# One step of a hybrid RWKV, LRU and memory-attention layer

A Trainium2 kernel in Tile, and a series of changes to it. Each change is traced through the code, then its result is given.

The kernel normalises the prompt and sample tokens, then runs a stream of projection units whose `use` callbacks consume PSUM results while phase code for attention, RWKV and the LRU is traced between `st.go` and `st.until` calls. Large matmuls use operands split into a high and a low F32R part; per-phase pools hold SBUF tiles by tag, `ps` gives four one-bank PSUM tiles and `psj` two two-bank ones. In the LRU, `conv`, `gates` and `scan` handle eight channel blocks of 128, with `scan` filling `ohl`, `lo_st` and the recurrence through `tensor_tensor_scan`. The three branch outputs are merged and projected by `final`. Semaphores and slot waits are generated from tile accesses, so data dependencies and the order of first writes within a tag decide what can run.

## The kernel

This version passes the check below. Parts that the changes do not touch are left out, as marked.

~~~python
import math
from contextlib import ExitStack
import concourse.bass as bass
import concourse.tile as tile
from concourse import mybir
from concourse._compat import with_exitstack
from concourse.masks import make_identity
F32 = mybir.dt.float32
F32R = mybir.dt.float32r
I32 = mybir.dt.int32
AF = mybir.ActivationFunctionType
ALU = mybir.AluOpType
AX = mybir.AxisListType
PSUM = bass.MemoryType.PSUM
DRAM = bass.MemoryType.DRAM
P = 128
D = 1024
KC = 8
TP = 512
NB = 8
NS = 8
N = TP + NB * NS
HN = N // 2
C = 64
NCH = N // C
HD = 64
NM = 256
XH = 4
XD = 256
NORM_EPS = 1e-6
GN_EPS = 64e-5
L2_EPS = 1e-12
LDC = -0.5 * math.exp(-0.5)
C_U = 0
C_ZA = 3200
C_XB = 4224
C_ZB = 5248
C_Q = 6272
C_ZC = 7296
C_G = 8320
class Kern:
    def __init__(self, ctx, tc, ins, outs):
# ... lines 43 to 45 left out
        self.cst = ctx.enter_context(tc.tile_pool(name="cst", bufs=1, reuse_waits="tile"))
        self.wp = ctx.enter_context(tc.tile_pool(name="wp", bufs=2, reuse_waits="tile"))
        self.psj = ctx.enter_context(tc.tile_pool(name="psj", bufs=2, space=PSUM))
        self.ps = ctx.enter_context(tc.tile_pool(name="ps", bufs=4, space=PSUM))
        self.dq = 0
    def dma(self, out, in_):
        self.nc.sync.dma_start(out, in_)
    def psb(self, name):
        return self.ps.tile([P, 512], F32, tag="ps1", name=name)
    def ps2(self, name):
        return self.psj.tile([P, 1024], F32, tag="psj", name=name)
    def rsqrt(self, pool, y, x, pn, n):
        nc = self.nc
        t = pool.tile([P, n], F32, tag=f"rsq{n}", name="rsq")
# ... lines 60 to 67 left out
    def constants(self):
        nc, cst = self.nc, self.cst
        self.ident = cst.tile([P, P], F32, name="ident")
        make_identity(nc, self.ident)
        self.maskc = cst.tile([P, P], F32, name="maskc")
        self.masks = cst.tile([P, P], F32, name="masks")
        with self.tc.tile_pool(name="ctmp", bufs=1, reuse_waits="tile") as tp:
            mb = tp.tile([P, P], F32, name="mb")
# ... lines 76 to 83 left out
            bm = tp.tile([P, 2, 8, 8], F32, name="bm")
            bm2 = tp.tile([P, 2, 8, 8], F32, name="bm2")
# ... lines 86 to 95 left out
            self.bmask = cst.tile([P, 8], F32, name="bmask")
            nc.gpsimd.tensor_copy(self.bmask, bm[:, 0, :, 0])
        self.bm4 = cst.tile([P, 4, 32], F32, name="bm4")
# ... lines 99 to 101 left out
        self.bones = cst.tile([P, P], F32R, name="bones")
# ... lines 103 to 105 left out
        self.bones2 = cst.tile([P, 2], F32, name="bones2")
# ... lines 107 to 109 left out
        self.smask = cst.tile([P, N], F32, name="smask")
# ... lines 111 to 113 left out
    def params(self, tp):
# ... lines 115 to 130 left out
        self.par = cst.tile([P, nt * P], F32, name="par")
        rows = [16] + [min(P, pos - t * P) for t in range(1, nt)]
        raws = [tp.tile([P, P], F32, name=f"praw{t}") for t in range(nt)]
# ... lines 134 to 146 left out
        par = self.par
        def pv(nm, j=0, n=1):
            return par[:, off[nm] + j:off[nm] + j + n]
        self.pv = pv
        fetch(0)
        self.fetch = lambda: [fetch(t) for t in range(1, nt)]
    def derived(self):
        nc, cst, pv = self.nc, self.cst, self.pv
        def der(nm, n):
            return cst.tile([P, n], F32, name=nm)
# ... lines 157 to 166 left out
    def softplus(self):
        nc, pv = self.nc, self.pv
        self.c4 = self.cst.tile([P, 8], F32, name="c4")
        t1 = self.cst.tile([P, 8], F32, name="sp1")
# ... lines 171 to 176 left out
    def norm_load(self, tp, src, rows):
        nc = self.nc
        nt = len(src)
        ss = tp.tile([P, nt], F32, name="ss")
        nc.vector.memset(ss, 1.0)
        xs = []
        for t in range(nt):
            x = tp.tile([P, D], F32, name=f"x{t}")
# ... lines 185 to 187 left out
    def norm_scale(self, tp, xs, ss, rows):
        nc = self.nc
        nt = len(xs)
        rs = tp.tile([P, nt], F32, name="rs")
        for t in range(nt):
            junk = tp.tile([P, D], F32, tag="junk", name="junk", bufs=1)
# ... lines 194 to 211 left out
    def weight(self, w, c0):
        nc = self.nc
        raw = self.wp.tile([P, KC, P], F32, tag="wraw", name="wraw")
        self.dma(raw, w[:, c0:c0 + P].rearrange("(k p) c -> p k c", p=P))
        hi = self.wp.tile([P, KC, P], F32R, tag="whi", name="whi")
        lo = self.wp.tile([P, KC, P], F32R, tag="wlo", name="wlo")
# ... lines 218 to 220 left out
    def rows_out(self, src, dsts):
        nc = self.nc
        for c0, n, parts in dsts:
            pt = self.psb("ro")
            nc.tensor.transpose(pt[:n, :P], src[:, c0:c0 + n], self.ident)
            rb = self.cst.tile([P, P], F32, tag="rowbuf", name="rowbuf", bufs=2)
            nc.scalar.copy(rb[:n, :], pt[:n, :P])
            for r0, m, d in parts:
                self.dma(d, rb[r0:r0 + m, :])
class Unit:
    def __init__(self, w, c0, x, use, label):
        self.w, self.c0, self.x, self.use, self.label = w, c0, x, use, label
        self.wt = None
class Stream:
# ... lines 235 to 240 left out
    def add(self, *units):
        self.first.extend(units)
    def add_fill(self, *units):
        self.fill.extend(units)
    def pick(self):
        if self.first:
            return self.first.pop(0)
        return self.fill.pop(0) if self.fill else None
    def load(self, u):
        if u is not None and u.wt is None:
            u.wt = self.K.weight(u.w, u.c0)
    def step(self):
        K = self.K
# ... lines 254 to 280 left out
        return True
    def go(self, n):
        for _ in range(n):
            if not self.step():
                return
    def until(self, label):
        while label not in self.done:
            assert self.step(), label
def token_ext(t, halo, n=NS):
    pr = t[:, 0:halo + TP]
    sm = t[:, halo + TP:halo + TP + NB * (halo + n)].rearrange("p (b s) -> p b s", s=halo + n)
    return pr, sm
def smp(t):
    return t[:, TP:N].rearrange("p (b s) -> p b s", s=NS)
XE = 3 + TP + NB * (3 + NS)
def spill_units(K, pool):
    nc, w = K.nc, K.i["w_in"][0]
    x = (K.xh, K.xl)
    def tile_():
        return pool.tile([P, XE], F32, tag="flt", name="flt", bufs=2)
    def gate(dst):
        def use(ps):
            t = tile_()[:, 0:N]
            nc.scalar.activation(t, ps, AF.Tanh, scale=0.5)
            K.dma(dst, t)
        return use
    def silu2(dst, src=None):
        def use(ps):
            t = tile_()[:, 0:N]
            nc.scalar.activation(t, ps, AF.Tanh, scale=0.5)
            nc.vector.scalar_tensor_tensor(t, t, 1.0, ps, op0=ALU.add, op1=ALU.mult)
            if src is not None:
                o = tile_()[:, 0:N]
                K.dma(o, src)
                nc.vector.scalar_tensor_tensor(t, t, 0.5, o, op0=ALU.mult, op1=ALU.mult)
            K.dma(dst, t)
        return use
    def conv_in(j):
        def use(ps):
            sc = K.par[:, K.off["state_conv"]:K.off["state_conv"] + 192].rearrange("p (b r j) -> p b r j", b=8, r=3)
            t = tile_()
            xp, xs = token_ext(t, 3)
            nc.gpsimd.memset(xp[:, 0:3], 0.0)
            nc.gpsimd.tensor_copy(xs[:, :, 0:3], sc[:, :, :, j])
            nc.scalar.copy(xp[:, 3:], ps[:, 0:TP])
            nc.scalar.copy(xs[:, :, 3:], smp(ps))
            K.dma(K.xbd[j], t)
# ... lines 328 to 333 left out
def branch_units(K, pool, b, w, oh, ol, place, out=None):
    nc = K.nc
    def mk(j):
        def use(pb):
            t = pool.tile([P, N], F32, tag="gtt", name="gtt", bufs=2)
            K.dma(t, K.gd[b, j])
            m = K.merged[:, j, :]
            if place == "first":
                nc.vector.scalar_tensor_tensor(m, t, 1.0, pb, op0=ALU.add, op1=ALU.mult)
                return
            nc.vector.scalar_tensor_tensor(t, t, 1.0, pb, op0=ALU.add, op1=ALU.mult)
            if place == "mid":
                nc.gpsimd.tensor_add(m, m, t)
            else:
                nc.vector.tensor_add(t, t, m)
                split(nc, out[0][:, j, :], out[1][:, j, :], t, 0.5)
        return Unit(w, P * j, (oh, ol), use, f"br{b}{j}")
    return [mk(j) for j in range(KC)]
def load_split(K, pool, src, oh, ol):
    nc = K.nc
    for k in range(KC):
        t = pool.tile([P, N], F32, tag="oxl", name="oxl", bufs=3)
        K.dma(t, src[k])
        split(nc, oh[:, k, :], ol[:, k, :], t)
def lru_phase(K, o2, then):
    nc, tc, i, pv = K.nc, K.tc, K.i, K.pv
    st = K.st
    lo_st = K.cst.tile([P, 9, 8], F32, name="lru_st")
    cv_st = K.cst.tile([P, 9, 3, 8], F32, name="conv_st")
    with tc.tile_pool(name="lru", bufs=2, reuse_waits="tile") as lp, tc.tile_pool(name="lruc", bufs=1, reuse_waits="tile") as lc:
        wbd = []
        for q, nm in enumerate(("w_rg_a", "w_rg_x")):
            w = lc.tile([P, KC, P], F32, name=f"wbd{q}")
            nc.gpsimd.memset(w, 0.0)
            src = i[nm][0].rearrange("(j two) i o -> two i j o", two=2)
            for h in range(2):
                nc.scalar.dma_start(w[64 * h:64 * h + 64, :, 64 * h:64 * h + 64], src[h])
            wbd.append(w)
        AE = TP + NB * 9
        ohl = []
        sl = K.par[:, K.off["state_lru"]:K.off["state_lru"] + 64].rearrange("p (b j) -> p b j", j=8)
        xcs, keep, args = {}, {}, {}
        def conv(j):
            xe = lp.tile([P, XE], F32, tag="xe", name="xe")
            xp, xs = token_ext(xe, 3)
            K.dma(xe, K.xbd[j])
            nc.gpsimd.tensor_copy(cv_st[:, 0, :, j], xp[:, TP:TP + 3])
            nc.gpsimd.tensor_copy(cv_st[:, 1:9, :, j], xs[:, :, NS:NS + 3])
            t = lp.tile([P, XE], F32, tag="cva", name="cva")
            M = XE - 3
            cw = [pv("conv_w", r * 8 + j) for r in range(4)]
            nc.scalar.activation(t[:, :M], xe[:, 0:M], AF.Identity, scale=cw[0], bias=pv("conv_b", j))
            for r in (1, 2):
                nc.vector.scalar_tensor_tensor(t[:, :M], xe[:, r:r + M], cw[r], t[:, :M], op0=ALU.mult, op1=ALU.add)
            xc = lp.tile([P, N], F32, tag="xc", name="xc")
            nc.vector.scalar_tensor_tensor(xc[:, 0:TP], xe[:, 3:3 + TP], cw[3], t[:, 0:TP], op0=ALU.mult, op1=ALU.add)
            ts = t[:, 515:515 + 88].rearrange("p (b s) -> p b s", s=11)[:, :, 0:8]
            nc.vector.scalar_tensor_tensor(smp(xc), xs[:, :, 3:], cw[3], ts, op0=ALU.mult, op1=ALU.add)
            xcs[j] = xc
        def gates(j):
            ar = args[j] = lp.tile([P, N], F32, tag="args", name="args", bufs=4)
            xc = xcs[j]
            gs = []
            for q, bh in enumerate((K.bah, K.bxh)):
                g = lp.tile([P, N], F32, tag=f"g{q}", name=f"g{q}")
                for s in range(2):
                    pg = K.psb(f"pg{q}")[:, 0:HN]
                    cs = slice(HN * s, HN * s + HN)
                    nc.tensor.matmul(pg, wbd[q][:, j, :], xc[:, cs], start=True, stop=True)
                    nc.scalar.activation(g[:, cs], pg, AF.Tanh, bias=bh[:, j:j + 1], scale=0.5)
                gs.append(g)
            gr, gi = gs
            c4 = K.c4[:, j:j + 1]
            nc.vector.tensor_scalar(gr, gr, c4, c4, op0=ALU.mult, op1=ALU.add)
            ae = lp.tile([P, AE], F32, tag="ae", name="ae", bufs=4)
            ap_, as_ = token_ext(ae, 0, 9)
            nc.gpsimd.memset(as_[:, :, 0:1], 0.0)
            nc.scalar.activation(ap_, gr[:, 0:TP], AF.Exp)
            nc.scalar.activation(as_[:, :, 1:9], smp(gr), AF.Exp)
            th = lp.tile([P, AE], F32, tag="th", name="th")[:, 0:N]
            nc.scalar.activation(th, gr, AF.Tanh, scale=-1.0)
            nc.scalar.activation(gr, gr, AF.Exp, scale=2.0)
            nc.vector.scalar_tensor_tensor(ar, gr, 1.0, th, op0=ALU.add, op1=ALU.mult)
            gx = lp.tile([P, N], F32, tag="gx", name="gx", bufs=4)
            nc.vector.scalar_tensor_tensor(gx, gi, 1.0, xc, op0=ALU.add, op1=ALU.mult)
            keep[j] = (ae, gx)
        def scan(j):
            ar = args[j]
            ae, gx = keep[j]
            z2 = lp.tile([P, N], F32, tag="z2", name="z2")
            K.dma(z2, K.zbd[j])
            be = lp.tile([P, AE], F32, tag="th", name="be")
            bp_, bs_ = token_ext(be, 0, 9)
            nc.gpsimd.tensor_copy(bs_[:, :, 0:1], sl[:, :, j:j + 1])
            nc.gpsimd.tensor_mul(bp_, ar[:, 0:TP], gx[:, 0:TP])
            nc.gpsimd.tensor_mul(bs_[:, :, 1:9], smp(ar), smp(gx))
            he = lp.tile([P, XE], F32, tag="cva", name="he")[:, 0:AE]
            nc.vector.tensor_tensor_scan(he, ae, be, 0.0, op0=ALU.mult, op1=ALU.add)
            hp_, hs_ = token_ext(he, 0, 9)
            nc.gpsimd.tensor_copy(lo_st[:, 0, j:j + 1], hp_[:, TP - 1:TP])
            nc.gpsimd.tensor_copy(lo_st[:, 1:9, j:j + 1], hs_[:, :, 8:9])
            o = lp.tile([P, N], F32, tag="g0", name="lo")
            nc.vector.scalar_tensor_tensor(o[:, 0:TP], hp_, 0.5, z2[:, 0:TP], op0=ALU.mult, op1=ALU.mult)
            nc.vector.scalar_tensor_tensor(smp(o), hs_[:, :, 1:9], 0.5, smp(z2), op0=ALU.mult, op1=ALU.mult)
            split(nc, ohl[0][:, j, :], ohl[1][:, j, :], o)
        def roots(j0):
            for j in range(j0, j0 + 4):
                nc.scalar.activation(args[j], args[j], AF.Sqrt, scale=0.25)
        for j in range(4):
            conv(j)
            st.go(6)
            gates(j)
            if j == 0:
                then()
            st.go(6)
        st.until("br27")
        ohl = [o2.tile([P, KC, N], F32R, tag=tag, name=tag) for tag in ("oh", "ol")]
        roots(0)
        for j in range(4, KC):
            conv(j)
            st.go(3)
            scan(j - 4)
            st.go(3)
            gates(j)
            st.go(3)
        roots(4)
        for j in range(4, KC):
            scan(j)
            st.go(6)
    lf = lo_st.rearrange("p a b -> p (a b)")
    K.rows_out(lf, [(0, 72, [(0, 8, K.o["lru_p"].rearrange("a b (j c) -> (a b j) c", c=P)),
                             (8, 64, K.o["lru_s"].rearrange("a b (j c) -> (a b j) c", c=P))])])
    cf = cv_st.rearrange("p a r b -> p (a r b)")
    cs = K.o["conv_s"].rearrange("a b r (j c) -> (a b r j) c", c=P)
    K.rows_out(cf, [(0, 120, [(0, 24, K.o["conv_p"].rearrange("a b r (j c) -> (a b r j) c", c=P)), (24, 96, cs[0:96])]),
                    (120, 96, [(0, 96, cs[96:192])])])
    return ohl
def split(nc, hi, lo, src, scale=None):
    if scale is None:
        nc.scalar.copy(hi, src)
        nc.vector.tensor_sub(lo, src, hi.bitcast(F32))
    else:
        nc.scalar.activation(hi, src, AF.Copy, scale=scale)
        nc.vector.scalar_tensor_tensor(lo, src, scale, hi.bitcast(F32), op0=ALU.mult, op1=ALU.subtract)
def memory(K, mh, ml, pool):
    nc, i = K.nc, K.i
    w = i["w_mem_kv"][0]
    nats = {}
    kh, kl = (pool.tile([P, KC, NM], F32R, name=n) for n in ("kh", "kl"))
    vh, vl = (pool.tile([P, 2, D], F32R, name=n) for n in ("vh", "vl"))
    def mk(cb):
        def use(ps):
            kv, c4 = cb // 8, cb % 4
            sb = pool.tile([P, NM], F32, tag="mkv", name="mkv", bufs=2)
            nc.vector.tensor_copy(sb, ps)
            if kv == 0:
                split(nc, kh[:, cb, :], kl[:, cb, :], sb)
            if c4 == 0:
                for mt in range(2):
                    nats[mt] = K.psb("kvn")
            for mt in range(2):
                nc.tensor.transpose(nats[mt][:, P * c4:P * c4 + P], sb[:, P * mt:P * mt + P], K.ident)
            if c4 == 3:
                cc = 512 * (cb % 8 // 4)
                dst = K.o["mem_k_p" if kv == 0 else "mem_v_p"][0, 0].rearrange("m h d -> m (h d)")
                for mt in range(2):
                    nat = pool.tile([P, 512], F32, tag="nat", name="nat", bufs=2)
                    nc.scalar.copy(nat, nats[mt])
                    K.dma(dst[mt * P:(mt + 1) * P, cc:cc + 512], nat)
                    if kv == 1:
                        split(nc, vh[:, mt, cc:cc + 512], vl[:, mt, cc:cc + 512], nat)
        return Unit(w, P * cb, (mh, ml), use, f"kv{cb}")
    return [mk(cb) for cb in range(16)], (kh, kl, vh, vl)
def softmax(K, pool, ps, bufs):
    nc = K.nc
    SC = XD ** -0.5
    mx = pool.tile([P, 4], F32, tag="mx", name="mx", bufs=4)
    nc.vector.tensor_reduce(mx[:, 0:1], ps, axis=AX.X, op=ALU.max)
    nc.vector.tensor_scalar(mx[:, 1:2], mx[:, 0:1], -SC, None, op0=ALU.mult)
    pr = pool.tile([P, NM], F32, tag="pr", name="pr", bufs=bufs)
    nc.scalar.activation(pr, ps, AF.Exp, bias=mx[:, 1:2], scale=SC, accum_out=mx[:, 2:3])
    nc.vector.reciprocal(mx[:, 3:4], mx[:, 2:3])
    nc.vector.tensor_scalar(pr, pr, mx[:, 3:4], None, op0=ALU.mult)
    return pr
def attention(K, xa, xp, kv, v_units, more):
    nc, i, st = K.nc, K.i, K.st
    kh, kl, vh, vl = kv
    qs = xa.tile([P, KC, NB * NS], F32, name="qs")
    qf = xa.tile([P, KC, TP], F32, name="qf")
    prs, pT = {}, {}
    def q_unit(j):
        def use(ps):
            nc.scalar.copy(qs[:, j, :], ps[:, TP:N])
            nc.scalar.copy(qf[:, j, :], ps[:, 0:TP])
        return Unit(i["w_in"][0], C_Q + P * j, (K.xh, K.xl), use, f"q{j}")
    def p_scores(h, n):
        qh, ql = (xp.tile([P, 2, TP], F32R, tag=t, name=t) for t in ("qh", "ql"))
        split(nc, qh, ql, qf[:, 2 * h:2 * h + 2, :])
        prs[h] = []
        for tt in range(4):
            ps = K.psb(f"s{h}{tt}")
            for dc in range(2):
                for q, (a, b) in enumerate(((qh, kh), (qh, kl), (ql, kh))):
                    nc.tensor.matmul(ps[:, :NM], a[:, dc, tt * P:(tt + 1) * P], b[:, 2 * h + dc, :],
                                     start=(dc == 0 and q == 0), stop=(dc == 1 and q == 2))
            prs[h].append(softmax(K, xp, ps[:, :NM], 4))
            st.go(n)
    def p_trans(h):
        pth = xp.tile([P, 2, TP], F32R, tag="pth", name="pth")
        ptl = xp.tile([P, 2, TP], F32R, tag="ptl", name="ptl")
        for mt in range(2):
            pt = K.psb(f"pt{h}{mt}")
            for tt in range(4):
                nc.tensor.transpose(pt[:, tt * P:(tt + 1) * P], prs[h][tt][:, mt * P:(mt + 1) * P], K.ident)
            split(nc, pth[:, mt, :], ptl[:, mt, :], pt)
        pT[h] = (pth, ptl)
    def p_out(h):
        pth, ptl = pT[h]
        for dc in range(2):
            po = K.psb(f"o{h}{dc}")
            cc = XD * h + P * dc
            for mt in range(2):
                for q, (a, b) in enumerate(((vh, pth), (vh, ptl), (vl, pth))):
                    nc.tensor.matmul(po, a[:, mt, cc:cc + P], b[:, mt, :],
                                     start=(mt == 0 and q == 0), stop=(mt == 1 and q == 2))
            ob = xp.tile([P, TP], F32, tag="ob", name="ob")
            nc.scalar.copy(ob, po)
            K.dma(K.ocd[2 * h + dc, :, 0:TP], ob)
    psS, psO, pts, qz = {}, {}, {}, {}
    def expand(eng, out, src, n):
        eng.tensor_mul(out, src.unsqueeze(2).to_broadcast([P, n, 4, 32]), K.bm4.unsqueeze(1).to_broadcast([P, n, 4, 32]))
    def rows(src, b, mt):
        t = xp.tile([P, D], F32, tag="kn", name="kn", bufs=3)
        K.dma(t, i[src][0, b, P * mt:P * mt + P].rearrange("p h d -> p (h d)"))
        return t
    def s_keys(g, b):
        if b == 0:
            qz[g] = xp.tile([P, KC, 4, 32], F32, tag="qz", name="qz")
            expand(nc.gpsimd, qz[g], qs[:, :, 32 * g:32 * g + 32], KC)
            psS[g] = K.psb(f"sS{g}")
        kt = xp.tile([P, KC, NM], F32, tag="kt", name="kt", bufs=2)
        for mt in range(2):
            kn = rows("cache_mem_k", 4 * g + b, mt)
            for c in range(2):
                pt = K.psb("skt")
                for u in range(4):
                    nc.tensor.transpose(pt[:, u * P:(u + 1) * P], kn[:, (4 * c + u) * P:(4 * c + u + 1) * P], K.ident)
                dst = kt[:, 4 * c:4 * c + 4, P * mt:P * mt + P]
                src = pt.rearrange("p (a b) -> p a b", b=P)
                if c == 0:
                    nc.scalar.copy(dst, src)
                else:
                    nc.vector.tensor_copy(dst, src)
        for dc in range(2):
            for h in range(XH):
                nc.tensor.matmul(psS[g][32 * h:32 * h + 32, :NM], qz[g][:, 2 * h + dc, b, :], kt[:, 2 * h + dc, :],
                                 start=(b == 0 and dc == 0), stop=(b == 3 and dc == 1), tile_position=(0, 32 * h))
    def s_soft(g):
        pr = softmax(K, xp, psS[g][:, :NM], 4)
        st.go(2)
        pt = K.psb("spt")
        for mt in range(2):
            nc.tensor.transpose(pt[:, mt * P:(mt + 1) * P], pr[:, mt * P:(mt + 1) * P], K.ident)
        pts[g] = xp.tile([P, 2 * XH, 4, 32], F32, tag="pts", name="pts")
        for mt in range(2):
            expand(nc.vector, pts[g][:, XH * mt:XH * mt + XH], pt[:, mt * P:(mt + 1) * P].rearrange("p (h c) -> p h c", c=32), XH)
    def s_values(g, b):
        if b == 0:
            psO[g] = K.psb(f"sO{g}")
        for mt in range(2):
            vn = rows("cache_mem_v", 4 * g + b, mt)
            for h in range(XH):
                nc.tensor.matmul(psO[g][32 * h:32 * h + 32, :XD], pts[g][:, XH * mt + h, b, :], vn[:, XD * h:XD * h + XD],
                                 start=(b == 0 and mt == 0), stop=(b == 3 and mt == 1), tile_position=(0, 32 * h))
    def s_out(g):
        on = xp.tile([P, XD], F32, tag="on", name="on")
        nc.scalar.copy(on, psO[g][:, :XD])
        os_ = xp.tile([P, KC, 32], F32, tag="os", name="os")
        for dc in range(2):
            po = K.psb("sot")
            nc.tensor.transpose(po[:, :P], on[:, dc * P:(dc + 1) * P], K.ident)
            nc.scalar.copy(os_.rearrange("p (h dc) t -> p h dc t", dc=2)[:, :, dc, :], po[:, :P].rearrange("p (h t) -> p h t", t=32))
        K.dma(K.ocd[:, :, TP + 32 * g:TP + 32 * g + 32].rearrange("a p t -> p a t"), os_)
    st.add(*[q_unit(j) for j in range(KC)])
    st.add(*v_units)
    st.add_fill(*more)
    st.until(f"q{KC - 1}")
    for b in range(4):
        s_keys(0, b)
        st.go(6)
    s_soft(0)
    p_scores(0, 2)
    st.go(4)
    s_values(0, 0)
    st.go(4)
    p_trans(0)
    st.until("kv15")
    s_values(0, 1)
    p_out(0)
    p_scores(1, 0)
    s_values(0, 2)
    st.go(1)
    p_trans(1)
    s_values(0, 3)
    p_out(1)
    s_out(0)
    s_keys(1, 0)
    p_scores(2, 0)
    s_keys(1, 1)
    st.go(1)
    p_trans(2)
    s_keys(1, 2)
    p_out(2)
    s_keys(1, 3)
    s_soft(1)
    p_scores(3, 0)
    s_values(1, 0)
    st.go(1)
    p_trans(3)
    s_values(1, 1)
# ... lines 654 to 658 left out
def rwkv_phase(K):
    nc, tc, i, pv, st = K.nc, K.tc, K.i, K.pv, K.st
    G = 2
    NG = KC // G
    H2 = 2 * NCH
    NQ = 2 * G * H2
    with ExitStack() as es:
        rc = es.enter_context(tc.tile_pool(name="rc", bufs=1, reuse_waits="tile"))
        rg = es.enter_context(tc.tile_pool(name="rg", bufs=G, reuse_waits="tile"))
        rt = es.enter_context(tc.tile_pool(name="rt", bufs=G, reuse_waits="tile"))
        dr = es.enter_context(tc.tile_pool(name="dr", bufs=2, space=DRAM))
        UE = 1 + TP + NB * 9
        PE_ = 8 * 65 + NB * 9
        shst = rc.tile([P, 9, 25], F32, name="shst")
        ue = [rc.tile([P, UE], F32, name=f"ue{q}") for q in range(2)]
        pe2 = rc.tile([P, G, PE_], F32, name="pe")
        pe = [pe2[:, q, :] for q in range(G)]
        rsv = [rc.tile([P, NCH, 2], F32, name=f"rsv{q}") for q in range(G)]
        on2 = rc.tile([P, G, 5, P], F32, name="onat")
        onat = [on2[:, q] for q in range(G)]
        sbd = [rc.tile([P, G, P], F32, name=f"sbd{r}") for r in range(2)]
        sbs = rc.tile([P, NB, P], F32, name="sbs")
# ... lines 681 to 689 left out
        xwh = rc.tile([P, N], F32R, name="xwh")
        xwl = rc.tile([P, N], F32R, name="xwl")
# ... lines 692 to 695 left out
        def u_unit(j, tag, after=None):
            def use(ps):
                dst_full = rt.tile([P, N + C if tag == "v" else N], F32, tag=tag or "k", name=tag or "xwa")
# ... lines 699 to 720 left out
        def group_units(g):
            out = []
            for tag, base in (("k", 8), ("r", 0), ("v", 16)):
                for p in range(G * g, G * g + G):
                    out.append(u_unit(base + p, tag))
            return out
        def chk(t):
            return t.rearrange("p (c t) -> p c t", t=C)
        class Pair:
            pass
        def prep_a(o):
            p, q = o.p, o.q
            o.k, o.r, o.v, o.vp = us[8 + p], us[p], us[16 + p], vp[16 + p]
            tw = rt.tile([P, N], F32, tag="tw", name="tw")
            ta = rt.tile([P, N], F32, tag="ta", name="ta")
            wl = rt.tile([P, P], F32, tag="wl", name="wl")
            for lo_, nm in ((0, "w_decay"), (64, "w_aaa")):
                K.dma(wl[lo_:lo_ + 64, :], i[nm][0][:, P * p:P * p + P])
            wlh = rt.tile([P, P], F32R, tag="wlh", name="wlh")
            wll = rt.tile([P, P], F32R, tag="wll", name="wll")
            split(nc, wlh, wll, wl)
            for lo_, dst, bias in ((0, tw, K.w0h), (64, ta, K.a0h)):
                for s in range(2):
                    pl = K.psb("lora")[:, 0:HN]
                    cs = slice(HN * s, HN * s + HN)
                    for n3, (a, b) in enumerate(((wlh, xwh), (wlh, xwl), (wll, xwh))):
                        nc.tensor.matmul(pl, a[lo_:lo_ + 64, :], b[lo_:lo_ + 64, cs], start=(n3 == 0), stop=(n3 == 2))
                    nc.scalar.activation(dst[:, cs], pl, AF.Tanh, bias=bias[:, p:p + 1], scale=0.5)
            nc.gpsimd.tensor_scalar(tw, tw, LDC, LDC, op0=ALU.mult, op1=ALU.add)
            lc = rt.tile([P, N], F32, tag="lc", name="lc")
            nc.vector.tensor_tensor_scan(lc, K.smask, tw, 0.0, op0=ALU.mult, op1=ALU.add)
            Pe = pe[q]
            o.Pp = Pe[:, 0:520].rearrange("p (c t) -> p c t", t=65)
            o.Ps = Pe[:, 520:592].rearrange("p (c t) -> p c t", t=9)
            nc.scalar.activation(o.Pp[:, :, 1:], lc[:, 0:TP].rearrange("p (c t) -> p c t", t=C), AF.Exp)
            nc.scalar.activation(o.Ps[:, :, 1:], smp(lc), AF.Exp)
            nc.scalar.activation(tw, lc, AF.Exp, scale=-1.0)
            nc.scalar.activation(lc, o.k, AF.Copy, scale=K.nkk[:, p:p + 1])
            sq = rt.tile([P, N], F32, tag="sq", name="sq")
            nc.scalar.activation(sq, lc, AF.Square)
            o.pinv, o.zn, o.ta, o.sq = tw, lc, ta, sq
        def prep_b(o):
            p, q = o.p, o.q
            pr_ = K.psb("rs")
            for c in range(NCH):
                nc.tensor.matmul(pr_[64:128, 2 * c:2 * c + 2], o.sq[:, C * c:C * c + C], K.bones2, start=True, stop=True)
            rvf = rsv[q][64:128].rearrange("p c h -> p (c h)")
            nc.vector.tensor_scalar(rvf, pr_[64:128, 0:18], -2.0, -2.0 * L2_EPS, op0=ALU.mult, op1=ALU.add)
            nc.vector.reciprocal(rvf, rvf)
            BK = o.BK = rg.tile([P, NCH, 2, C], F32, tag="BK", name="BK")
            ZR = o.ZR = rg.tile([P, NCH, 2, C], F32, tag="ZR", name="ZR")
            zn, ta, sq = o.zn, o.ta, o.sq
            nc.vector.tensor_mul(ZR[:, 0:8, 0, :], chk(zn)[:, 0:8, :], o.Pp[:, :, 0:C])
            nc.vector.tensor_mul(ZR[:, 8, 0, :].rearrange("p (b s) -> p b s", s=NS), smp(zn), o.Ps[:, :, 0:NS])
            nc.gpsimd.tensor_mul(ZR[:, 0:8, 1, :], chk(o.r)[:, 0:8, :], o.Pp[:, :, 1:])
            nc.gpsimd.tensor_mul(ZR[:, 8, 1, :].rearrange("p (b s) -> p b s", s=NS), smp(o.r), o.Ps[:, :, 1:])
            nc.vector.scalar_tensor_tensor(sq, ta, 1.0, zn, op0=ALU.add, op1=ALU.mult)
            nc.vector.tensor_mul(BK[:, :, 1, :], chk(sq), chk(o.pinv))
            nc.scalar.activation(ta, ta, AF.Identity, scale=K.kah[:, p:p + 1], bias=K.kac[:, p:p + 1])
            nc.vector.tensor_mul(o.k, o.k, ta)
            nc.gpsimd.tensor_mul(BK[:, :, 0, :], chk(o.k), chk(o.pinv))
            nc.gpsimd.tensor_mul(ta, o.r, o.k)
            o.bon = rg.tile([P, N], F32, tag="bon", name="bon")
        def bonus(o):
            hi = rt.tile([P, N], F32R, tag="tw", name="bonh")
            lo = rt.tile([P, N], F32R, tag="lc", name="bonl")
# ... lines 787 to 793 left out
        def prep_c(o):
            q, BK, ZR = o.q, o.BK, o.ZR
            rv = rsv[q]
            UV = o.UV = UV2[0][:, q]
            BKn = o.BKn = rg.tile([P, NCH, P], F32, tag="BKn", name="BKn")
# ... lines 799 to 814 left out
            M1 = o.M1 = rg.tile([P, H2, P], F32, tag="M1", name="M1")
# ... lines 816 to 827 left out
        def invert(prs):
            d1 = dr.tile([NQ, 32, 32], F32, tag="d1", name="d1")
# ... lines 830 to 834 left out
            X = rg.tile([P, NCH, 2, C], F32, tag="BK", name="X").rearrange("p a b c -> p (a b c)")
            Xf = X[0:NQ, 0:1024]
            X = Xf.rearrange("p (a b) -> p a b", b=32)
            K.dma(X, d1)
            tmp = rt.tile([P, N], F32, tag="sq", name="Xt")[0:NQ, 0:256]
# ... lines 840 to 846 left out
            XT = rg.tile([P, NCH, 2, C], F32, tag="BK", name="XT").rearrange("p a b c -> p (a b c)")
            XT = XT[0:G * H2, 0:1024].rearrange("p (a b) -> p a b", b=32)
            nc.vector.tensor_copy(XT, X[0:G * H2].rearrange("p a b -> p b a"))
            d2 = dr.tile([NQ, 32, 32], F32, tag="d2", name="d2")
            d3 = dr.tile([G * H2, 32, 32], F32, tag="d3", name="d3")
            K.dma(d3, XT)
            K.dma(d2, X)
            for o in prs:
                o.xz = rt.tile([P, 640], F32, tag="xz", name="xz")[:, 0:32 * H2].rearrange("p (a b) -> p a b", b=32)
                K.dma(o.xz[64:96], d3[o.q * H2:(o.q + 1) * H2].rearrange("q s t -> s q t"))
                for blk in (1, 0):
                    q0 = (blk * G + o.q) * H2
                    K.dma(o.M1[64 + 32 * blk:96 + 32 * blk, :, 32 * blk:32 * blk + 32],
                          d2[q0:q0 + H2].rearrange("q s t -> s q t"))
        def invert2(prs):
            for g0 in (0, 9):
                for o in prs:
                    pz = K.psb("z1")
                    for g in range(g0, g0 + 9):
                        nc.tensor.matmul(pz[96:128, 32 * (g - g0):32 * (g - g0) + 32], o.M1[64:96, g, 32:64],
                                         o.xz[64:96, g, :], start=True, stop=True, tile_position=(64, 96))
                    nc.scalar.copy(o.xz[96:128, g0:g0 + 9, :].rearrange("p a b -> p (a b)"), pz[96:128, 0:288])
                for o in prs:
                    pw = K.psb("w12")
                    for g in range(g0, g0 + 9):
                        nc.tensor.matmul(pw[64:96, 32 * (g - g0):32 * (g - g0) + 32], o.xz[96:128, g, :],
                                         o.M1[96:128, g, 32:64], start=True, stop=True, tile_position=(96, 64))
                    nc.scalar.copy(o.M1[64:96, g0:g0 + 9, 32:64], pw[64:96, 0:288].rearrange("p (a b) -> p a b", b=32))
        def solve(os, c, inter):
# ... lines 876 to 883 left out
            rh = rt.tile([P, G * P], F32, tag="rh", name="rh", bufs=1)
# ... lines 885 to 893 left out
        def outs(os, c, inter):
# ... lines 895 to 904 left out
            nc.scalar.copy(on2[ob:ob + 64, q:q + m, c // 2, :],
                           pO[ob:ob + 64, 0:P * m].rearrange("p (n v) -> p n v", v=P))
        def chain(os, c):
            cur, nxt = sbd[(c + 1) % 2], sbd[c % 2]
            def inter(o, out, w):
                if c == 0:
                    return True
                nc.tensor.matmul(out, o.ZR[:, c, w, :], cur[:, o.q, :], start=True, stop=False, skip_group_check=True,
                                 tile_position=(0, out.base_partition()))
                return False
            if c > 0:
                nc.gpsimd.tensor_mul(nxt, cur, pe2[:, :, 65 * c + C:65 * c + C + 1].to_broadcast([P, G, P]))
            solve(os, c, inter)
            pS = K.psb("dS")
            for o in os:
                for h in range(2):
                    hs = slice(C * h, C * h + C)
                    nc.tensor.matmul(pS[hs, C * o.q:C * o.q + C], o.BKn[:, c, hs], o.UV[:, c, hs], start=True, stop=True,
                                     tile_position=(0, 64 * h))
            pS3 = pS[:, 0:G * C].rearrange("p (q v) -> p q v", v=C)
            for h in range(2):
                a = slice(64 * h, 64 * h + 64)
                if c == 0:
                    nc.vector.tensor_copy(nxt[a, :, a], pS3[a])
                else:
                    nc.vector.tensor_add(nxt[a, :, a], pS3[a], nxt[a, :, a])
            outs(os, c, inter)
            for o in os:
                o.cur = nxt[:, o.q, :]
        def state_out(o):
            pt = K.psb("Sf")
            nc.tensor.transpose(pt[:, 0:P], o.cur, K.ident)
            sf = rt.tile([P, P], F32, tag="wl", name="sf")
# ... lines 938 to 940 left out
        def big(name):
            return rg.tile([P, NCH, 2, C], F32, tag="BK", name=name).rearrange("p a b c -> p (a b c)")[:, 0:NB * P].rearrange(
                "p (b c) -> p b c", c=P)
        def sample_a(o):
# ... lines 945 to 955 left out
            s1 = o.s1 = rt.tile([P, NB, 64], F32, tag="s1", name="s1", bufs=1)
            nc.vector.tensor_copy(s1.rearrange("p b v -> p (b v)"), pt)
            nc.gpsimd.tensor_mul(s1, s1, o.Ps[:, :, 8:9].to_broadcast([P, NB, 64]))
            o.zx = zx = rt.tile([P, N], F32, tag="sq", name="zx")[:, 0:512].rearrange("p (w g b t) -> p w g b t", w=2, g=2, b=4)
# ... lines 960 to 992 left out
        def gn_a(o):
            On = onat[o.q]
            stt = rt.tile([P, 30], F32, tag="gst", name="gst")
# ... lines 996 to 999 left out
            og2 = rt.tile([P, 640], F32, tag="xz", name="og2").rearrange("p (a b) -> p a b", b=64)
# ... lines 1001 to 1005 left out
        def gn_b(o):
            On = onat[o.q]
            oT = rt.tile([P, 640], F32, tag="xz", name="oT")[:, 0:N]
# ... lines 1009 to 1017 left out
            nc.gpsimd.tensor_add(oT, oT, o.bon)
            st.until(f"za{o.p}")
            nc.vector.scalar_tensor_tensor(oT, oT, 0.5, za[o.p], op0=ALU.mult, op1=ALU.mult)
            K.dma(K.oad[o.p], oT)
        za = {}
        UV2 = [None]
        def za_unit(p):
            def use(ps):
                t = rt.tile([P, N], F32, tag="tza", name="tza")
                nc.scalar.activation(t, ps, AF.Tanh, scale=0.5)
                nc.vector.scalar_tensor_tensor(t, t, 1.0, ps, op0=ALU.add, op1=ALU.mult)
                za[p] = t
# ... lines 1030 to 1032 left out
        def pairs(g):
            prs = []
            for q in range(G):
                o = Pair()
                o.p, o.q, o.cur = G * g + q, q, None
                prs.append(o)
            for o in prs:
                st.until(f"u{16 + o.p}")
            return prs
        prs = pairs(0)
        for o in prs:
            prep_a(o)
            st.go(4)
        for g in range(NG):
            for o in prs:
                prep_b(o)
                st.go(6)
            UV2[0] = rg.tile([P, G, NCH, P], F32, tag="UV", name="UV", bufs=1)
            for o in prs:
                prep_c(o)
                st.go(3)
            invert(prs)
            for o in prs:
                bonus(o)
            st.go(45)
            invert2(prs)
            if g + 1 < NG:
                st.add(*group_units(g + 1))
            for c in range(8):
                chain(prs, c)
                st.go(6)
                if c in (1, 4):
                    sample_a(prs[c // 4])
                if c in (2, 5):
                    sample_b(prs[c // 4])
                if c in (3, 6):
                    sample_c(prs[c // 4])
            st.add(*[za_unit(o.p) for o in prs])
            nxt = pairs(g + 1) if g + 1 < NG else []
            for o in prs:
                state_out(o)
                gn_a(o)
            for o in nxt:
                prep_a(o)
                st.go(4)
            for o in prs:
                gn_b(o)
            prs = nxt
        ss = K.o["shift_s"].rearrange("a b (j c) -> (a b j) c", c=P)
        K.rows_out(shst.rearrange("p a b -> p (a b)"),
                   [(0, 125, [(0, 25, K.o["shift_p"].rearrange("a b (j c) -> (a b j) c", c=P)), (25, 100, ss[0:100])]),
                    (125, 100, [(0, 100, ss[100:200])])])
def final(K, mh, ml, fp):
    nc, tc, i = K.nc, K.tc, K.i
    w = i["w_out"][0]
    W = 256
    NW = D // W
    rows = [P] * 4 + [64]
    ss = fp.tile([P, 5, NW + 2], F32, name="fss")
    for p in range(NW):
        c0 = W * p
        wh = fp.tile([P, KC, W], F32R, tag="woh", name="woh", bufs=2)
        wl = fp.tile([P, KC, W], F32R, tag="wol", name="wol", bufs=2)
        for cq in range(2):
            raw = K.wp.tile([P, KC, P], F32, tag="wraw", name="wraw")
# ... lines 1098 to 1101 left out
        for t in range(5):
# ... lines 1103 to 1110 left out
            junk = fp.tile([P, W], F32, tag="fj", name="fj", bufs=2)
# ... lines 1112 to 1123 left out
def hybrid_step(ctx: ExitStack, tc: tile.TileContext, ins, outs):
    nc = tc.nc
    K = Kern(ctx, tc, ins, outs)
    st = K.st = Stream(K)
    def pool(stack, name, bufs=1, **kw):
        return stack.enter_context(tc.tile_pool(name=name, bufs=bufs, reuse_waits="tile", **kw))
    dp = ctx.enter_context(tc.tile_pool(name="dsc", bufs=1, space=DRAM))
    K.oad = dp.tile([KC, P, N], F32, name="oad")
    K.ocd = dp.tile([KC, P, N], F32, name="ocd")
    K.ocz = dp.tile([KC, P, N], F32, name="ocz")
    K.gd = dp.tile([3, KC, P, N], F32, name="gd")
    K.xbd = dp.tile([KC, P, XE], F32, name="xbd")
    K.zbd = dp.tile([KC, P, N], F32, name="zbd")
    xstack = ExitStack()
    xa = pool(xstack, "xt", side="right")
    K.xh = xa.tile([P, KC, N], F32R, name="xh")
    K.xl = xa.tile([P, KC, N], F32R, name="xl")
    K.constants()
    fp = pool(ctx, "flp")
    with ExitStack() as es:
        mp = pool(es, "mem")
        mem, xp = ins["mem_prompt"][0], ins["x_prompt"][0]
        rm, rx = [P] * 2, [P] * 4 + [64]
        with ExitStack() as e2:
# ... lines 1148 to 1150 left out
            K.params(pool(e2, "praw"))
            xx, xss = K.norm_load(npx, [xp[t * P:(t + 1) * P, :] for t in range(4)] +
                                  [ins["x_sample"].rearrange("b s d -> (b s) d")], rx)
            mh = mp.tile([P, KC, NM], F32R, name="mh")
            ml = mp.tile([P, KC, NM], F32R, name="ml")
# ... lines 1156 to 1160 left out
            K.norm_scale(npx, xx, xss, rx)
            st.go(24)
            K.fetch()
            K.derived()
            for k in range(KC):
                K.norm_t(xx, rx, "g_norm", K.xh, K.xl, k)
                st.go(5)
        attention(K, mp, pool(es, "xs"), kv, units[8:], spill_units(K, fp))
    K.softplus()
    rwkv_phase(K)
    for j in range(KC):
        st.until(f"zc{j}")
    K.merged = pool(ctx, "mg").tile([P, KC, N], F32, name="merged")
    o2 = pool(ctx, "o2", bufs=2)
    def operand():
        return [o2.tile([P, KC, N], F32R, tag=tag, name=tag) for tag in ("oh", "ol")]
    oc, oa = operand(), operand()
    load_split(K, o2, K.ocz, *oc)
    for j in range(KC):
        st.until(f"zb{j}")
    xstack.close()
    st.add(*branch_units(K, o2, 2, ins["w_br_c"][0], *oc, "first"))
    st.add(*branch_units(K, o2, 0, ins["w_br_a"][0], *oa, "mid"))
    ob = lru_phase(K, o2, lambda: load_split(K, o2, K.oad, *oa))
    st.until("br07")
    mhl = operand()
    st.add(*branch_units(K, o2, 1, ins["w_br_b"][0], *ob, "last", mhl))
    with ExitStack() as es:
        fp = pool(es, "fin")
        K.xr = [fp.tile([P, D], F32, name=f"xr{t}") for t in range(5)]
# ... lines 1191 to 1193 left out
        K.gf = fp.tile([P, D], F32, name="gf")
        K.dma(K.gf, ins["g_final"].unsqueeze(0).to_broadcast([P, D]))
        st.until("br17")
        final(K, *mhl, fp)
_INS = ["x_prompt", "x_sample", "mem_prompt", "state_rwkv", "state_shift", "state_lru", "state_conv", "cache_mem_k",
        "cache_mem_v", "g_norm", "w_in", "mu_shift", "w0", "w_decay", "a0", "w_aaa", "k_k", "k_a", "r_k", "gn_g", "gn_b",
        "conv_w", "conv_b", "w_rg_a", "b_rg_a", "w_rg_x", "b_rg_x", "lru_lambda", "g_mem", "w_mem_kv", "w_br_a", "w_br_b",
        "w_br_c", "w_out", "g_final"]
_OUTS = [("y_prompt", (1, 512, 1024)), ("y_sample", (8, 8, 1024)), ("rwkv_p", (1, 1, 16, 64, 64)),
# ... lines 1203 to 1205 left out
def kernel(**inputs):
# ... lines 1207 to 1213 left out
    for name in _INS:
        a = _np.ascontiguousarray(inputs[name])
        arrays[f"in_{name}"] = a
        ins[name] = nc.dram_tensor(f"in_{name}", a.shape, _mybir.dt.from_np(a.dtype), kind="ExternalInput").ap()
    for name, shape in _OUTS:
        outs[name] = nc.dram_tensor(f"out_{name}", shape, _mybir.dt.float32, kind="ExternalOutput").ap()
# ... lines 1220 to 1224 left out
~~~

## The check

Each version is built for the chip and then run in the instruction-level simulator with its race detector on. The run must end, and the outputs must be finite and agree with the reference within bounds. A version can fail by a data race (a PSUM bank conflict among them), a semaphore race, a deadlock, NaN or inf, wrong values, a read of memory that it has not written, or a refusal by the build. The simulator fills memory that was never written with NaN and refuses most reads of bytes that still belong to an earlier tile. Tile gives a tile its slot at its first write; tiles of one tag take their slots in the order in which the code first writes them, while other ready work may be reordered; a deadlock over slots is found when the kernel is built.

## Change 1, to the kernel above

~~~diff
--- before.py
+++ after.py
@@ -382,7 +382,7 @@
             t = lp.tile([P, XE], F32, tag="cva", name="cva")
             M = XE - 3
             cw = [pv("conv_w", r * 8 + j) for r in range(4)]
-            nc.scalar.activation(t[:, :M], xe[:, 0:M], AF.Identity, scale=cw[0], bias=pv("conv_b", j))
+            nc.vector.tensor_scalar(t[:, :M], xe[:, 0:M], cw[0], pv("conv_b", j), op0=ALU.mult, op1=ALU.add)
             for r in (1, 2):
                 nc.vector.scalar_tensor_tensor(t[:, :M], xe[:, r:r + M], cw[r], t[:, :M], op0=ALU.mult, op1=ALU.add)
             xc = lp.tile([P, N], F32, tag="xc", name="xc")
@@ -391,16 +391,18 @@
             nc.vector.scalar_tensor_tensor(smp(xc), xs[:, :, 3:], cw[3], ts, op0=ALU.mult, op1=ALU.add)
             xcs[j] = xc
         def gates(j):
-            ar = args[j] = lp.tile([P, N], F32, tag="args", name="args", bufs=4)
+            if j % 4 == 0:
+                args[j // 4] = lp.tile([P, 4, N], F32, tag="args", name="args", bufs=1)
+            ar = args[j // 4][:, j % 4, :]
             xc = xcs[j]
             gs = []
             for q, bh in enumerate((K.bah, K.bxh)):
+                pg = K.ps2(f"pg{q}")[:, 224:224 + N]
+                for s in range(2):
+                    nc.tensor.matmul(pg[:, HN * s:HN * s + HN], wbd[q][:, j, :], xc[:, HN * s:HN * s + HN],
+                                     start=True, stop=True)
                 g = lp.tile([P, N], F32, tag=f"g{q}", name=f"g{q}")
-                for s in range(2):
-                    pg = K.psb(f"pg{q}")[:, 0:HN]
-                    cs = slice(HN * s, HN * s + HN)
-                    nc.tensor.matmul(pg, wbd[q][:, j, :], xc[:, cs], start=True, stop=True)
-                    nc.scalar.activation(g[:, cs], pg, AF.Tanh, bias=bh[:, j:j + 1], scale=0.5)
+                nc.scalar.activation(g, pg, AF.Tanh, bias=bh[:, j:j + 1], scale=0.5)
                 gs.append(g)
             gr, gi = gs
             c4 = K.c4[:, j:j + 1]
@@ -418,15 +420,15 @@
             nc.vector.scalar_tensor_tensor(gx, gi, 1.0, xc, op0=ALU.add, op1=ALU.mult)
             keep[j] = (ae, gx)
         def scan(j):
-            ar = args[j]
+            ar = args[j // 4][:, j % 4, :]
             ae, gx = keep[j]
             z2 = lp.tile([P, N], F32, tag="z2", name="z2")
             K.dma(z2, K.zbd[j])
             be = lp.tile([P, AE], F32, tag="th", name="be")
             bp_, bs_ = token_ext(be, 0, 9)
             nc.gpsimd.tensor_copy(bs_[:, :, 0:1], sl[:, :, j:j + 1])
-            nc.gpsimd.tensor_mul(bp_, ar[:, 0:TP], gx[:, 0:TP])
-            nc.gpsimd.tensor_mul(bs_[:, :, 1:9], smp(ar), smp(gx))
+            nc.vector.scalar_tensor_tensor(bp_, ar[:, 0:TP], 0.5, gx[:, 0:TP], op0=ALU.mult, op1=ALU.mult)
+            nc.vector.scalar_tensor_tensor(bs_[:, :, 1:9], smp(ar), 0.5, smp(gx), op0=ALU.mult, op1=ALU.mult)
             he = lp.tile([P, XE], F32, tag="cva", name="he")[:, 0:AE]
             nc.vector.tensor_tensor_scan(he, ae, be, 0.0, op0=ALU.mult, op1=ALU.add)
             hp_, hs_ = token_ext(he, 0, 9)
@@ -436,30 +438,22 @@
             nc.vector.scalar_tensor_tensor(o[:, 0:TP], hp_, 0.5, z2[:, 0:TP], op0=ALU.mult, op1=ALU.mult)
             nc.vector.scalar_tensor_tensor(smp(o), hs_[:, :, 1:9], 0.5, smp(z2), op0=ALU.mult, op1=ALU.mult)
             split(nc, ohl[0][:, j, :], ohl[1][:, j, :], o)
-        def roots(j0):
-            for j in range(j0, j0 + 4):
-                nc.scalar.activation(args[j], args[j], AF.Sqrt, scale=0.25)
-        for j in range(4):
+        for j in range(KC):
             conv(j)
-            st.go(6)
+            st.go(8 if j < 4 else 4)
             gates(j)
             if j == 0:
                 then()
-            st.go(6)
-        st.until("br27")
-        ohl = [o2.tile([P, KC, N], F32R, tag=tag, name=tag) for tag in ("oh", "ol")]
-        roots(0)
-        for j in range(4, KC):
-            conv(j)
-            st.go(3)
-            scan(j - 4)
-            st.go(3)
-            gates(j)
-            st.go(3)
-        roots(4)
-        for j in range(4, KC):
-            scan(j)
-            st.go(6)
+            st.go(8 if j < 4 else 4)
+            if j % 4 == 3:
+                if j == 3:
+                    st.until("br27")
+                    ohl = [o2.tile([P, KC, N], F32R, tag=tag, name=tag) for tag in ("oh", "ol")]
+                a = args[j // 4]
+                nc.scalar.activation(a, a, AF.Sqrt)
+                for jj in range(j - 3, j + 1):
+                    scan(jj)
+                    st.go(3)
     lf = lo_st.rearrange("p a b -> p (a b)")
     K.rows_out(lf, [(0, 72, [(0, 8, K.o["lru_p"].rearrange("a b (j c) -> (a b j) c", c=P)),
                              (8, 64, K.o["lru_s"].rearrange("a b (j c) -> (a b j) c", c=P))])])
@@ -621,8 +615,8 @@
     for b in range(4):
         s_keys(0, b)
         st.go(6)
+    p_scores(0, 2)
     s_soft(0)
-    p_scores(0, 2)
     st.go(4)
     s_values(0, 0)
     st.go(4)
~~~

This change moves the LRU conv's first tap to `nc.vector`, computes gates from one `ps2` tile, groups `args` four wide with one `Sqrt` per group, and runs `p_scores(0, 2)` before `s_soft(0)`. Two things are to be checked: whether the one-slot `args` tile is rewritten only after its last `scan` read, and whether the four `pr` slots serve `p_scores(0, 2)` and `s_soft(0)` without a circular wait.

`args` has `bufs=1`. `gates(0)` first writes group 0's tile and `gates(4)` group 1's. At `j == 3` the `Sqrt` and `scan(0)` to `scan(3)` are traced; the last read of `args` there is the product into `bs_[:, :, 1:9]` of `scan(3)`. None of these needs anything from `gates(4)`, so the slot comes free and the rewrite follows the last read.

`softmax` takes `pr` with four slots in both callers. `p_scores(0, 2)` now takes all four, one per `tt`, and `prs[0]` keeps them until the transposes of `p_trans(0)` have read them. `s_soft(0)` then asks for a fifth, first written by its `Exp`, which must wait for `p_trans(0)`.

`p_trans(0)` writes `pt00` and `pt01`, tiles of tag `ps1`. Tiles of one tag are first written in code order, and `spt` of `s_soft(0)` stands before them. The first write of `spt` is a transpose that reads the fifth `pr`. So `pr` waits for `p_trans(0)`, `p_trans(0)` for `spt`, and `spt` for `pr`: a deadlock.

Verdict: it deadlocks.

Result: the version deadlocked.

~~~text
DeadlockException: Deadlock detected!
Tile kn_1732 (needed by I-1733, InstDMACopy from kernel.py::52) is waiting for a slot of tag 'kn' (without tag= or offset=, a tile's tag is its name) of pool 'xs' (bufs=3); all of that tag's slots are held by kn_1571, kn_1577, kn_1726.
Tile pr_1535 (needed by I-1536, InstActivation from kernel.py::508) is waiting for a slot of tag 'pr' (without tag= or offset=, a tile's tag is its name) of pool 'xs' (bufs=4); all of that tag's slots are held by pr_1441, pr_1468, pr_1488, pr_1508.
Tile qh_1941 (needed by I-1943, InstTensorCopy from kernel.py::467) is waiting for a slot of tag 'qh' (without tag= or offset=, a tile's tag is its name) of pool 'xs' (bufs=1); all of that tag's slots are held by qh_1758.
[cut]
~~~

## Change 2, to the kernel above

~~~diff
--- before.py
+++ after.py
@@ -382,7 +382,7 @@
             t = lp.tile([P, XE], F32, tag="cva", name="cva")
             M = XE - 3
             cw = [pv("conv_w", r * 8 + j) for r in range(4)]
-            nc.scalar.activation(t[:, :M], xe[:, 0:M], AF.Identity, scale=cw[0], bias=pv("conv_b", j))
+            nc.vector.tensor_scalar(t[:, :M], xe[:, 0:M], cw[0], pv("conv_b", j), op0=ALU.mult, op1=ALU.add)
             for r in (1, 2):
                 nc.vector.scalar_tensor_tensor(t[:, :M], xe[:, r:r + M], cw[r], t[:, :M], op0=ALU.mult, op1=ALU.add)
             xc = lp.tile([P, N], F32, tag="xc", name="xc")
@@ -391,16 +391,18 @@
             nc.vector.scalar_tensor_tensor(smp(xc), xs[:, :, 3:], cw[3], ts, op0=ALU.mult, op1=ALU.add)
             xcs[j] = xc
         def gates(j):
-            ar = args[j] = lp.tile([P, N], F32, tag="args", name="args", bufs=4)
+            if j % 4 == 0:
+                args[j // 4] = lp.tile([P, 4, N], F32, tag="args", name="args", bufs=1)
+            ar = args[j // 4][:, j % 4, :]
             xc = xcs[j]
             gs = []
             for q, bh in enumerate((K.bah, K.bxh)):
+                pg = K.ps2(f"pg{q}")[:, 224:224 + N]
+                for s in range(2):
+                    nc.tensor.matmul(pg[:, HN * s:HN * s + HN], wbd[q][:, j, :], xc[:, HN * s:HN * s + HN],
+                                     start=True, stop=True)
                 g = lp.tile([P, N], F32, tag=f"g{q}", name=f"g{q}")
-                for s in range(2):
-                    pg = K.psb(f"pg{q}")[:, 0:HN]
-                    cs = slice(HN * s, HN * s + HN)
-                    nc.tensor.matmul(pg, wbd[q][:, j, :], xc[:, cs], start=True, stop=True)
-                    nc.scalar.activation(g[:, cs], pg, AF.Tanh, bias=bh[:, j:j + 1], scale=0.5)
+                nc.scalar.activation(g, pg, AF.Tanh, bias=bh[:, j:j + 1], scale=0.5)
                 gs.append(g)
             gr, gi = gs
             c4 = K.c4[:, j:j + 1]
@@ -418,15 +420,15 @@
             nc.vector.scalar_tensor_tensor(gx, gi, 1.0, xc, op0=ALU.add, op1=ALU.mult)
             keep[j] = (ae, gx)
         def scan(j):
-            ar = args[j]
+            ar = args[j // 4][:, j % 4, :]
             ae, gx = keep[j]
             z2 = lp.tile([P, N], F32, tag="z2", name="z2")
             K.dma(z2, K.zbd[j])
             be = lp.tile([P, AE], F32, tag="th", name="be")
             bp_, bs_ = token_ext(be, 0, 9)
             nc.gpsimd.tensor_copy(bs_[:, :, 0:1], sl[:, :, j:j + 1])
-            nc.gpsimd.tensor_mul(bp_, ar[:, 0:TP], gx[:, 0:TP])
-            nc.gpsimd.tensor_mul(bs_[:, :, 1:9], smp(ar), smp(gx))
+            nc.vector.scalar_tensor_tensor(bp_, ar[:, 0:TP], 0.5, gx[:, 0:TP], op0=ALU.mult, op1=ALU.mult)
+            nc.vector.scalar_tensor_tensor(bs_[:, :, 1:9], smp(ar), 0.5, smp(gx), op0=ALU.mult, op1=ALU.mult)
             he = lp.tile([P, XE], F32, tag="cva", name="he")[:, 0:AE]
             nc.vector.tensor_tensor_scan(he, ae, be, 0.0, op0=ALU.mult, op1=ALU.add)
             hp_, hs_ = token_ext(he, 0, 9)
@@ -445,21 +447,16 @@
             gates(j)
             if j == 0:
                 then()
-            st.go(6)
-        st.until("br27")
-        ohl = [o2.tile([P, KC, N], F32R, tag=tag, name=tag) for tag in ("oh", "ol")]
-        roots(0)
-        for j in range(4, KC):
-            conv(j)
-            st.go(3)
-            scan(j - 4)
-            st.go(3)
-            gates(j)
-            st.go(3)
-        roots(4)
-        for j in range(4, KC):
-            scan(j)
-            st.go(6)
+            st.go(8 if j < 4 else 4)
+            if j % 4 == 3:
+                if j == 3:
+                    st.until("br27")
+                    ohl = [o2.tile([P, KC, N], F32R, tag=tag, name=tag) for tag in ("oh", "ol")]
+                a = args[j // 4]
+                nc.scalar.activation(a, a, AF.Sqrt)
+                for jj in range(j - 3, j + 1):
+                    scan(jj)
+                    st.go(3)
     lf = lo_st.rearrange("p a b -> p (a b)")
     K.rows_out(lf, [(0, 72, [(0, 8, K.o["lru_p"].rearrange("a b (j c) -> (a b j) c", c=P)),
                              (8, 64, K.o["lru_s"].rearrange("a b (j c) -> (a b j) c", c=P))])])
@@ -1044,6 +1041,7 @@
             prep_a(o)
             st.go(4)
         for g in range(NG):
+            print('FILL group',g,len(st.fill),len(st.first))
             for o in prs:
                 prep_b(o)
                 st.go(6)
@@ -1058,6 +1056,7 @@
             invert2(prs)
             if g + 1 < NG:
                 st.add(*group_units(g + 1))
+            print('FILL chain',g,len(st.fill),len(st.first))
             for c in range(8):
                 chain(prs, c)
                 st.go(6)
@@ -1170,6 +1169,7 @@
     rwkv_phase(K)
     for j in range(KC):
         st.until(f"zc{j}")
+    print('FILL end',len(st.fill),len(st.first))
     K.merged = pool(ctx, "mg").tile([P, KC, N], F32, name="merged")
     o2 = pool(ctx, "o2", bufs=2)
     def operand():
~~~

This change moves the LRU conv's first tap to `nc.vector`, computes gates from one `ps2` tile, groups `args` by four, replaces the later LRU loops with a block inside the first loop, and adds prints. Two things are to be checked: whether each matmul half in `pg` stays inside one PSUM bank, and whether the remaining loop writes all `KC` blocks of `ohl`, `lo_st` and `cv_st` before they are read.

`ps2` gives a `[P, 1024]` F32 tile, and the slice `224:224 + N` covers columns 224 to 799. Half 0 writes 224 to 511 and half 1 writes 512 to 799, 288 columns each. The Trainium skill, page "PSUM — Partial Sum Buffer", gives a bank 512 fp32 values and keeps a matmul output inside one; the split falls on column 512, so this place holds.

The diff deletes both later loops, but the remaining header is still `for j in range(4):`. The condition `j % 4 == 3` is therefore true once, and `jj` runs from 0 to 3. `conv(j)` is the only writer of `cv_st` at block `j`, and `scan(j)` of `lo_st` and `ohl`. Blocks 4 to 7 are never written.

`lo_st` is `[P, 9, 8]`, so 9 × 4 = 36 of its 72 columns still hold the NaN fill. `K.rows_out(lf, ...)` transposes all 72 into its `ro` tile, and half the rows are NaN. The gaps in `cv_st` and `ohl` are read by later code: `K.rows_out(cf, ...)` and the `br1` units.

Verdict: it produces NaN or inf.

Result: the version produced NaN or inf.

~~~text
NonfiniteError: ro_11891 has 4608 nan elements, 50%
~~~

## Change 3, to the kernel above

~~~diff
--- before.py
+++ after.py
@@ -382,7 +382,7 @@
             t = lp.tile([P, XE], F32, tag="cva", name="cva")
             M = XE - 3
             cw = [pv("conv_w", r * 8 + j) for r in range(4)]
-            nc.scalar.activation(t[:, :M], xe[:, 0:M], AF.Identity, scale=cw[0], bias=pv("conv_b", j))
+            nc.vector.tensor_scalar(t[:, :M], xe[:, 0:M], cw[0], pv("conv_b", j), op0=ALU.mult, op1=ALU.add)
             for r in (1, 2):
                 nc.vector.scalar_tensor_tensor(t[:, :M], xe[:, r:r + M], cw[r], t[:, :M], op0=ALU.mult, op1=ALU.add)
             xc = lp.tile([P, N], F32, tag="xc", name="xc")
@@ -391,16 +391,18 @@
             nc.vector.scalar_tensor_tensor(smp(xc), xs[:, :, 3:], cw[3], ts, op0=ALU.mult, op1=ALU.add)
             xcs[j] = xc
         def gates(j):
-            ar = args[j] = lp.tile([P, N], F32, tag="args", name="args", bufs=4)
+            if j % 4 == 0:
+                args[j // 4] = lp.tile([P, 4, N], F32, tag="args", name="args", bufs=1)
+            ar = args[j // 4][:, j % 4, :]
             xc = xcs[j]
             gs = []
             for q, bh in enumerate((K.bah, K.bxh)):
+                pg = K.ps2(f"pg{q}")[:, 224:224 + N]
+                for s in range(2):
+                    nc.tensor.matmul(pg[:, HN * s:HN * s + HN], wbd[q][:, j, :], xc[:, HN * s:HN * s + HN],
+                                     start=True, stop=True)
                 g = lp.tile([P, N], F32, tag=f"g{q}", name=f"g{q}")
-                for s in range(2):
-                    pg = K.psb(f"pg{q}")[:, 0:HN]
-                    cs = slice(HN * s, HN * s + HN)
-                    nc.tensor.matmul(pg, wbd[q][:, j, :], xc[:, cs], start=True, stop=True)
-                    nc.scalar.activation(g[:, cs], pg, AF.Tanh, bias=bh[:, j:j + 1], scale=0.5)
+                nc.scalar.activation(g, pg, AF.Tanh, bias=bh[:, j:j + 1], scale=0.5)
                 gs.append(g)
             gr, gi = gs
             c4 = K.c4[:, j:j + 1]
@@ -418,15 +420,15 @@
             nc.vector.scalar_tensor_tensor(gx, gi, 1.0, xc, op0=ALU.add, op1=ALU.mult)
             keep[j] = (ae, gx)
         def scan(j):
-            ar = args[j]
+            ar = args[j // 4][:, j % 4, :]
             ae, gx = keep[j]
             z2 = lp.tile([P, N], F32, tag="z2", name="z2")
             K.dma(z2, K.zbd[j])
             be = lp.tile([P, AE], F32, tag="th", name="be")
             bp_, bs_ = token_ext(be, 0, 9)
             nc.gpsimd.tensor_copy(bs_[:, :, 0:1], sl[:, :, j:j + 1])
-            nc.gpsimd.tensor_mul(bp_, ar[:, 0:TP], gx[:, 0:TP])
-            nc.gpsimd.tensor_mul(bs_[:, :, 1:9], smp(ar), smp(gx))
+            nc.vector.scalar_tensor_tensor(bp_, ar[:, 0:TP], 0.5, gx[:, 0:TP], op0=ALU.mult, op1=ALU.mult)
+            nc.vector.scalar_tensor_tensor(bs_[:, :, 1:9], smp(ar), 0.5, smp(gx), op0=ALU.mult, op1=ALU.mult)
             he = lp.tile([P, XE], F32, tag="cva", name="he")[:, 0:AE]
             nc.vector.tensor_tensor_scan(he, ae, be, 0.0, op0=ALU.mult, op1=ALU.add)
             hp_, hs_ = token_ext(he, 0, 9)
@@ -436,30 +438,22 @@
             nc.vector.scalar_tensor_tensor(o[:, 0:TP], hp_, 0.5, z2[:, 0:TP], op0=ALU.mult, op1=ALU.mult)
             nc.vector.scalar_tensor_tensor(smp(o), hs_[:, :, 1:9], 0.5, smp(z2), op0=ALU.mult, op1=ALU.mult)
             split(nc, ohl[0][:, j, :], ohl[1][:, j, :], o)
-        def roots(j0):
-            for j in range(j0, j0 + 4):
-                nc.scalar.activation(args[j], args[j], AF.Sqrt, scale=0.25)
-        for j in range(4):
+        for j in range(KC):
             conv(j)
-            st.go(6)
+            st.go(8 if j < 4 else 4)
             gates(j)
             if j == 0:
                 then()
-            st.go(6)
-        st.until("br27")
-        ohl = [o2.tile([P, KC, N], F32R, tag=tag, name=tag) for tag in ("oh", "ol")]
-        roots(0)
-        for j in range(4, KC):
-            conv(j)
-            st.go(3)
-            scan(j - 4)
-            st.go(3)
-            gates(j)
-            st.go(3)
-        roots(4)
-        for j in range(4, KC):
-            scan(j)
-            st.go(6)
+            st.go(8 if j < 4 else 4)
+            if j % 4 == 3:
+                if j == 3:
+                    st.until("br27")
+                    ohl = [o2.tile([P, KC, N], F32R, tag=tag, name=tag) for tag in ("oh", "ol")]
+                a = args[j // 4]
+                nc.scalar.activation(a, a, AF.Sqrt)
+                for jj in range(j - 3, j + 1):
+                    scan(jj)
+                    st.go(3)
     lf = lo_st.rearrange("p a b -> p (a b)")
     K.rows_out(lf, [(0, 72, [(0, 8, K.o["lru_p"].rearrange("a b (j c) -> (a b j) c", c=P)),
                              (8, 64, K.o["lru_s"].rearrange("a b (j c) -> (a b j) c", c=P))])])
@@ -1044,6 +1038,7 @@
             prep_a(o)
             st.go(4)
         for g in range(NG):
+            print('FILL group',g,len(st.fill),len(st.first))
             for o in prs:
                 prep_b(o)
                 st.go(6)
@@ -1058,6 +1053,7 @@
             invert2(prs)
             if g + 1 < NG:
                 st.add(*group_units(g + 1))
+            print('FILL chain',g,len(st.fill),len(st.first))
             for c in range(8):
                 chain(prs, c)
                 st.go(6)
@@ -1170,6 +1166,7 @@
     rwkv_phase(K)
     for j in range(KC):
         st.until(f"zc{j}")
+    print('FILL end',len(st.fill),len(st.first))
     K.merged = pool(ctx, "mg").tile([P, KC, N], F32, name="merged")
     o2 = pool(ctx, "o2", bufs=2)
     def operand():
~~~

This change moves the LRU conv's first tap to `nc.vector`, computes gates from one `ps2` tile, groups `args` by four with one `Sqrt` each, merges the LRU loops into one over `KC`, and adds prints. Two things are to be checked: whether each matmul half in `pg` stays inside one PSUM bank, and whether the one-slot `args` tile is rewritten only after the last `scan` read of the earlier group.

`pg` is columns 224 to 799 of a `[P, 1024]` F32 tile. Its matmuls write 224 to 511 and 512 to 799, and the second bank starts at column 512 (the Trainium skill, "PSUM — Partial Sum Buffer"). Each half has its own bank, so neither `start=True` clears the other's bits. One `Tanh` reads both banks, which the Trainium skill's "Advanced Engine Details and Errata" allows. `pg` now shares the two `psj` slots with the stream's units, but the `use` callbacks of `branch_units` need nothing from `gates`, so those slots come free without a circle.

`args` has one slot of four `N`-wide blocks. `gates(0)` to `gates(3)` fill group 0; at `j == 3` the `Sqrt` covers all four blocks and `scan(0)` to `scan(3)` read them, before `gates(4)` is traced. `ae` and `gx` have four slots, enough for the pairs in `keep`. Those scans need nothing from group 1, so the slot frees before its rewrite without a circle.

The deleted `scale=0.25` put 0.5 on the root; now `Sqrt` has no scale and each product into `be` carries 0.5 once. The loop runs all eight `j`, so every block of `ohl`, `lo_st` and `cv_st` is written.

Verdict: it passes the check.

Result: the version passed the check.

## Change 4, on top of change 3

~~~diff
--- before.py
+++ after.py
@@ -427,8 +427,8 @@
             be = lp.tile([P, AE], F32, tag="th", name="be")
             bp_, bs_ = token_ext(be, 0, 9)
             nc.gpsimd.tensor_copy(bs_[:, :, 0:1], sl[:, :, j:j + 1])
-            nc.vector.scalar_tensor_tensor(bp_, ar[:, 0:TP], 0.5, gx[:, 0:TP], op0=ALU.mult, op1=ALU.mult)
-            nc.vector.scalar_tensor_tensor(bs_[:, :, 1:9], smp(ar), 0.5, smp(gx), op0=ALU.mult, op1=ALU.mult)
+            nc.gpsimd.tensor_mul(bp_, ar[:, 0:TP], gx[:, 0:TP])
+            nc.gpsimd.tensor_mul(bs_[:, :, 1:9], smp(ar), smp(gx))
             he = lp.tile([P, XE], F32, tag="cva", name="he")[:, 0:AE]
             nc.vector.tensor_tensor_scan(he, ae, be, 0.0, op0=ALU.mult, op1=ALU.add)
             hp_, hs_ = token_ext(he, 0, 9)
~~~

This change replaces the two `scalar_tensor_tensor` products that fill `be` in `scan` with two `nc.gpsimd.tensor_mul` calls. Two things are to be checked: whether the factor 0.5 on the root held in `args` is applied exactly once between `gates` and the scan into `he`, and whether every part of `be` is written by `nc.gpsimd` before `tensor_tensor_scan` reads it.

`gates` forms `gi` as a `Tanh` of half its argument and `gx` as `(gi + 1) * xc`, which is twice the sigmoid times `xc`. It forms `ar` as `(exp(2 gr) + 1) * tanh(-gr)`, which is 1 − a² for a = `exp(gr)`. The scan input must therefore be 0.5 times the root times `gx`. `nc.scalar.activation(a, a, AF.Sqrt)` has no scale, and the two `nc.gpsimd.tensor_mul` calls carry no constant. In the version it starts from, the root's 0.5 stood only in the two lines removed here. It is now applied zero times.

`be` has `AE` = 584 columns: 512 in `bp_`, 8 initial states in `bs_[:, :, 0:1]` and 64 in `bs_[:, :, 1:9]`. All three writes are on `nc.gpsimd`, and the scan on `nc.vector` depends on each, so this place holds.

The prompt scan starts from 0.0 and is linear in `be`, so the prompt part of `he` is doubled. `lo_st` carries it into `lru_p`. In `lru_s` only the initial state enters unscaled, so it is wrong too, and `o` passes the error into `ohl`.

Verdict: it gives wrong values.

Result: the version gave wrong values.

~~~text
output 0 (1, 512, 1024): relative error 2.293e-02 (under 2e-2 is asked for); farthest at (0, 427, 658): -4.581639766693115 for -3.553178548812866
output 1 (8, 8, 1024): relative error 9.250e-03 (under 2e-2 is asked for); farthest at (0, 6, 868): -12.33503532409668 for -11.923868179321289
output 2 (1, 1, 16, 64, 64): relative error 5.352e-06 (under 2e-2 is asked for); farthest at (0, 0, 1, 17, 24): 7.541357040405273 for 7.54144287109375
output 3 (1, 1, 3200): relative error 4.387e-07 (under 2e-2 is asked for); farthest at (0, 0, 2897): 0.1345825344324112 for 0.13457965850830078
output 4 (1, 1, 1024): relative error 1.000e+00 (under 2e-2 is asked for); farthest at (0, 0, 23): 7.2179365158081055 for 3.608973264694214
[cut]
~~~
